# A change to a kernel

A Trainium2 kernel in raw Bass. Each change is traced through the code before it is run; then its result is given, and at the end why.

## The inputs

From the reference program:

~~~python
D_MODEL = 1024
BATCH = 1
SEQ = 1024
DEPTH = 1
CHUNK = 64
WINDOW = 128
WIN_CHUNKS = WINDOW // CHUNK
A_HEADS = 8
A_KV_HEADS = 2
A_HEAD_DIM = 64
A_GROUP = A_HEADS // A_KV_HEADS
B_HEADS = 8
B_Q_RANK = 256
B_KV_RANK = 128
B_NOPE_DIM = 64
B_ROPE_DIM = 32
B_V_DIM = 64
B_QK_DIM = B_NOPE_DIM + B_ROPE_DIM
ROPE_THETA = 10000.0
Q_BLOCK = 128
D_FF = 4 * D_MODEL
N_BRANCH = 2
EPS = 1e-6
A_Q_COLS = A_HEADS * A_HEAD_DIM
A_KV_COLS = A_KV_HEADS * A_HEAD_DIM
GATE_COLS = N_BRANCH * D_MODEL
COL_SIZES = [A_Q_COLS, A_KV_COLS, A_KV_COLS, B_Q_RANK, B_KV_RANK, B_ROPE_DIM, GATE_COLS]
COL_SPLITS = [int(v) for v in np.cumsum(COL_SIZES)[:-1]]
IN_COLS = int(sum(COL_SIZES))
A_OUT = A_HEADS * A_HEAD_DIM
B_OUT = B_HEADS * B_V_DIM
kernel_name = "hybrid_swa_sink_mla_gated_block"
_drawn_inputs = setup_inputs
def setup_inputs(seed: int = 0) -> dict:
    key = jax.random.key(seed)
    ks = jax.random.split(key, 24)
    f32 = jnp.float32
    def nrm(k, shape, scale):
        return jax.random.normal(k, shape, f32) * scale
    def gain(k, dim):
        return 1.0 + 0.02 * jax.random.normal(k, (DEPTH, dim), f32)
    offs = jax.random.randint(ks[1], (BATCH, 1), 0, 64, dtype=jnp.int32) * CHUNK
    positions = (offs + jnp.arange(SEQ, dtype=jnp.int32)[None, :]).astype(jnp.int32)
    return {
        "x": nrm(ks[0], (BATCH, SEQ, D_MODEL), 1.0),
        "positions": positions,
        "g_mix": gain(ks[2], D_MODEL),
        "w_in": nrm(ks[3], (DEPTH, D_MODEL, IN_COLS), D_MODEL ** -0.5),
        "b_gate": nrm(ks[4], (DEPTH, GATE_COLS), 0.1),
        "g_qa": gain(ks[5], A_HEAD_DIM),
        "g_ka": gain(ks[6], A_HEAD_DIM),
        "sinks_a": nrm(ks[7], (DEPTH, A_HEADS), 0.5),
        "g_cq": gain(ks[8], B_Q_RANK),
        "g_ckv": gain(ks[9], B_KV_RANK),
        "w_uq": nrm(ks[10], (DEPTH, B_Q_RANK, B_HEADS * B_QK_DIM), B_Q_RANK ** -0.5),
        "w_ukv": nrm(ks[11], (DEPTH, B_KV_RANK, B_HEADS * (B_NOPE_DIM + B_V_DIM)), B_KV_RANK ** -0.5),
        "g_qb": gain(ks[12], B_QK_DIM),
        "g_kb": gain(ks[13], B_QK_DIM),
        "w_branch_a": nrm(ks[14], (DEPTH, A_OUT, D_MODEL), A_OUT ** -0.5),
        "w_branch_b": nrm(ks[15], (DEPTH, B_OUT, D_MODEL), B_OUT ** -0.5),
        "w_out": nrm(ks[16], (DEPTH, D_MODEL, D_MODEL), D_MODEL ** -0.5),
        "g_mlp": gain(ks[17], D_MODEL),
        "w_ff1": nrm(ks[18], (DEPTH, D_MODEL, D_FF), D_MODEL ** -0.5),
        "w_ff2": nrm(ks[19], (DEPTH, D_FF, D_MODEL), D_FF ** -0.5),
    }
def setup_inputs(seed=0):
    import zlib
    import numpy as np
    out = dict(_drawn_inputs(seed))
    spreads = {}
    factors = {'g_mix': 8.0,
     'b_gate': 8.0,
     'g_qa': 8.0,
     'g_ka': 8.0,
     'sinks_a': 8.0,
     'g_cq': 8.0,
     'g_ckv': 8.0,
     'g_qb': 8.0,
     'g_kb': 8.0,
     'g_mlp': 9.264}
    for name, (base, spread) in spreads.items():
        noise = np.random.default_rng([zlib.crc32(name.encode()), seed]).standard_normal(out[name].shape)
        drawn = base * np.exp(spread * noise) if base else spread * noise
        out[name] = __import__('jax').numpy.asarray(drawn.astype(out[name].dtype))
    for name, factor in factors.items():
        out[name] = (out[name] * factor).astype(out[name].dtype)
    return out
~~~

## The kernel

This version passes the check below. Parts that the changes do not touch are left out, as marked.

~~~python
from contextlib import ExitStack
import numpy as np
import concourse.bass as bass
from concourse import mybir
F32 = mybir.dt.float32
F32R = mybir.dt.float32r
I32 = mybir.dt.int32
ACT = mybir.ActivationFunctionType
ALU = mybir.AluOpType
AX = mybir.AxisListType
P = 128
S = 1024
D = 1024
T = S // P
KD = D // P
HALF = S // 2
# ... lines 17 to 21 left out
B_HEADS, NOPE, ROPE, V_DIM = 8, 64, 32, 64
QK = NOPE + ROPE
RH = ROPE // 2
B_GROUP = 2
B_GROUPS = B_HEADS // B_GROUP
# ... lines 27 to 30 left out
R_CQ, R_CKV, R_KR, R_END = 0, 256, 384, 416
# ... lines 32 to 43 left out
Q_BLOCK = 4
BLOCKS = B_HEADS * T // Q_BLOCK
HEAD_SLOTS = Q_BLOCK + T
N_SLOTS = B_HEADS * HEAD_SLOTS
P_RING = 3
S_RING = 2
KQ_RING = 4
SC_RING = 3
BW_RING = 4
POINTS = 4
# ... lines 54 to 61 stand in the diff
PI_A = float(np.float32(6.28125))
PI_B = float(np.float32(np.round((TWO_PI - PI_A) * 2 ** 20) / 2 ** 20))
PI_C = float(np.float32(TWO_PI - PI_A - PI_B))
ROUND = float(1.5 * 2 ** 23)
SIN_MAX = 3.1415925
def build(nc, x, positions, g_mix, w_in, b_gate, g_qa, g_ka, sinks_a, g_cq, g_ckv,
          w_uq, w_ukv, g_qb, g_kb, w_branch_a, w_branch_b, w_out, g_mlp, w_ff1, w_ff2, out):
    x_d = x[0].rearrange("(t p) d -> t p d", p=P)
    out_d = out[0].rearrange("(t p) d -> t p d", p=P)
    w_in_d, w_uq_d, w_ukv_d = w_in[0], w_uq[0], w_ukv[0]
    w_out_d, w1_d, w2_d = w_out[0], w_ff1[0], w_ff2[0]
    with ExitStack() as ctx:
# ... lines 74 to 100 left out
        b_ss = const("b_ss", [P, T, 2 * B_GROUP])
        b_ms = const("b_ms", [P, T, 2 * B_GROUP])
        b_rstd = const("b_rstd", [P, T, 2 * B_GROUP])
# ... lines 104 to 109 left out
        b_nmax = const("b_nmax", [P, 2, Q_BLOCK])
        b_part = const("b_part", [P, 2, 2])
        b_sum = const("b_sum", [P, 2, Q_BLOCK])
        b_rsum = const("b_rsum", [P, 2, Q_BLOCK])
# ... lines 114 to 116 left out
        for t_ in (ident, b_gate_c, g_qa_c, g_ka_c, gqk_a, g_cq_c, g_ckv_c, g_qb_c, g_kb_c,
                   gqk_b, g_qr, g_kr, sink_r, pos_i, pos_c, inv_f, minus_half, x_ss, x_ms, x_rstd, z_ss, z_ms,
                   z_rstd, b_ss, b_ms, b_rstd, cos_t, sin_t, kr_rot, a_nmax, a_sum, a_rsum, b_nmax, b_part, b_sum,
                   b_rsum, probe):
# ... lines 121 to 125 left out
        def place(name, kib, shape, dt=F32):
            pad = int(kib * 1024) - used
            with nc.sbuf_tensor("pad_" + name, [P, pad // 4], F32):
                with nc.sbuf_tensor(name, shape, dt) as t_:
                    return t_
# ... lines 131 to 153 left out
        ptA = [place(f"ptA{i}", 132.75 + 2 * i, [P, 2, A_GROUP, CHUNK]) for i in range(2)]
        v_even = place("v_even", 136.75, [P, T, A_KV * A_DIM])
        cqT = place("cqT", 140.75, [P, 2, S])
        ckvT = place("ckvT", 148.75, [P, S])
        pos_row_i = place("pos_row_i", 140.75, [P, S], I32)
        pos_row = place("pos_row", 144.75, [P, CHUNK + S])
        yTa = place("yTa", 161, [P, 4, S])
        w_at = [189, 191.5]
        wuq = [place(f"wuq{i}", w_at[i], [P, 2, B_GROUP * QK]) for i in range(2)]
# ... lines 163 to 169 stand in the diff
        qT_hi = [place(f"qT_hi{i}", kq_at[i], [P, S], F32R) for i in range(KQ_RING)]
        qT_lo = [place(f"qT_lo{i}", kq_at[i] + 4, [P, S], F32R) for i in range(KQ_RING)]
        kT_hi = [place(f"kT_hi{i}", kq_at[i] + 8, [P, S], F32R) for i in range(KQ_RING)]
        kT_lo = [place(f"kT_lo{i}", kq_at[i] + 12, [P, S], F32R) for i in range(KQ_RING)]
        p_diag = [place(f"p_diag{i}", 40 + 2 * i, [P, HALF]) for i in range(Q_BLOCK)]
        p_full = [place(f"p_full{i}", 48 + 2 * i, [P, HALF]) for i in range(P_RING)]
        r_row = [place(f"r_row{i}", 54 + 2 * i, [P, HALF]) for i in range(2)]
        y_raw = [place(f"y_raw{i}", 58 + 2 * i, [P, HALF]) for i in range(2)]
        yT_hi = [place(f"yT_hi{j}", (72, 76, 80, 84, 88, 128, 136, 140.75)[j], [P, S], F32R) for j in range(8)]
# ... lines 179 to 202 left out
        gate_d = nc.dram_tensor("gate_store", (2 * KD, P, S), F32, kind="Internal").ap()
        r_d = nc.dram_tensor("r_store", (2, P, Q_BLOCK), F32, kind="Internal").ap()
        PS = ctx.enter_context(nc.psum_tensor("PS", [P, 8, 512], F32))
# ... lines 206 to 230 left out
        gate_stored = [sem(f"gate_stored{i}") for i in range(2)]
# ... lines 232 to 267 left out
        nmax_ready = sem("nmax_ready")
        nmax_landed = [sem(f"nmax_landed{i}") for i in range(2)]
        st_done = sem("st_done")
# ... lines 271 to 274 left out
        rsum_b_ready = sem("rsum_b_ready")
        r_stored = sem("r_stored")
# ... lines 277 to 283 left out
        proj_done = sem("proj_done")
        proj_act_read = sem("proj_act_read")
        proj_dve_read = sem("proj_dve_read")
# ... lines 287 to 293 left out
        qk_ready = sem("qk_ready")
# ... lines 295 to 346 left out
        def wait_small_read(eng, n):
            if n in A_BY_ACT:
                eng.wait_ge(aT_act_ready, A_BY_ACT.index(n) + 1)
            else:
                eng.wait_ge(aT_dve_ready, A_BY_DVE.index(n) + 1)
# ... lines 352 to 380 left out
        def slot(t):
            h, r = t // HEAD_SLOTS, t % HEAD_SLOTS
            half, kt = (0, r) if r < Q_BLOCK else (1, r - Q_BLOCK)
            return h, half, kt, P * max(0, kt - Q_BLOCK * half)
        def block_end(u):
            return HEAD_SLOTS * (u // 2) + (Q_BLOCK if u % 2 == 0 else HEAD_SLOTS)
        def diagonal(t):
            h, half, kt, c0 = slot(t)
            return kt >= Q_BLOCK * half
        def p_tile(t):
            h, half, kt, c0 = slot(t)
            return p_diag[kt - Q_BLOCK * half] if diagonal(t) else p_full[(Q_BLOCK * h + kt) % P_RING]
        def p_tile_before(t):
            h, half, kt, c0 = slot(t)
            if diagonal(t):
                return t - T if half else t - Q_BLOCK
            n = Q_BLOCK * h + kt - P_RING
            return HEAD_SLOTS * (n // Q_BLOCK) + Q_BLOCK + n % Q_BLOCK
        def prep_bank(g, p):
            return 7 if p % 2 else 4
        APPROX = {1: 0, 2: 1, 4: 2, 5: 3, 7: 4, 8: 5, 10: 6, 11: 7}
        CHUNKS_OF = tuple((n, c) for n in range(T) for c in range(0, (n + 1) * P, HALF))
        N_CHUNKS = len(CHUNKS_OF)
        def chunk(a):
            n, c = CHUNKS_OF[a % N_CHUNKS]
            return a // N_CHUNKS, n, c, min(HALF, (n + 1) * P - c)
        def chunk_at(t):
# ... lines 408 to 417 stand in the diff
        def a_step(p):
            return p - A_AT if 0 <= p - A_AT < N_A + 3 else None
# ... lines 420 to 435 stand in the diff
                return [(1, p) for p in range(2 * T) if FIRST[p] == r]
            if h > 2 * (B_GROUPS - 2):
                return []
            g = (h + 3) // 2
            return [(g, (0 if h % 2 else T) + p) for p in range(T) if EVEN[p] == r]
        n_const = [0]
        block = ctx.enter_context(nc.Block())
        @block.sync
        def _(sp):
# ... lines 445 to 465 left out
            with nc.allow_non_contiguous_dma(reason="gains and biases, a few KiB in all"):
# ... lines 467 to 475 left out
                load(g_qr[:, :], g_qb[0:1, NOPE:QK].partition_broadcast(P))
                load(g_kr[:, :], g_kb[0:1, NOPE:QK].partition_broadcast(P))
# ... lines 478 to 485 left out
                             w_in_d[:, Z_COLS + u * P:Z_COLS + (u + 1) * P].rearrange("(k p) n -> p k n", p=P)
                             ).then_inc(graw_landed[u % 2], 16)
            def group_load(g):
                s = g % 2
                sp.dma_start(wuq[s][:, :, :], w_uq_d[:, g * B_GROUP * QK:(g + 1) * B_GROUP * QK].rearrange(
                    "(k p) n -> p k n", p=P)).then_inc(wb_landed[s], 16)
                sp.dma_start(wukv[s][:, :], w_ukv_d[:, g * B_GROUP * P:(g + 1) * B_GROUP * P]).then_inc(wb_landed[s], 16)
            for u in range(4):
# ... lines 494 to 500 stand in the diff
                    gate_load(u + 4)
                if u == 8:
                    sp.wait_ge(aT_done, 18)
# ... lines 504 to 520 stand in the diff
            def sum_move(u):
# ... lines 522 to 531 stand in the diff
                             ).then_inc(r_landed[s], 16)
            def branch_load(e):
                b, d = ORDER[e]
                if e >= BW_RING:
                    sp.wait_ge(bw_ready, e - BW_RING + 1)
                w = (w_branch_a, w_branch_b)[b][0]
                sp.dma_start(b_raw[e % BW_RING][:, :, :], w[:, d * P:(d + 1) * P].rearrange("(k p) n -> p k n", p=P)
                             ).then_inc(bw_landed[e % BW_RING], 16)
            def fetch_a(d):
                if d >= 4:
                    sp.wait_ge(gate_mul, ORDER.index((0, d - 4)) + 1)
                sp.dma_start(gate_a[:, d, :], gate_d[d]).then_inc(ga_landed[d % 4], 16)
            def fetch_b(d):
# ... lines 545 to 573 stand in the diff
            sp.wait_ge(yB_ready, BLOCKS)
            for d in range(4):
                fetch_b(d)
            for d in range(4, KD):
                fetch_a(d)
            for e in range(8, 12):
                branch_load(e)
            for d in range(4, KD):
                fetch_b(d)
# ... lines 583 to 622 left out
        def _(pool):
# ... lines 624 to 692 left out
            def half(n):
                return slice(4 * (n % 2), 4 * (n % 2) + 4)
            def b_power(n):
                ts = half(n)
                pool.wait_ge(b_ms_ready, n + 1)
                pool.wait_ge(proj_act_read, 4 * (n + 1))
                power(b_rstd[:, ts, :], b_ms[:, ts, :], 4 * 2 * B_GROUP, (P, 4, 2 * B_GROUP)).then_inc(b_rstd_ready, 1)
            def b_scale(n):
                ts = half(n)
                pool.wait_ge(b_rstd_ready, n + 1)
                r = b_rstd[:, ts, :].rearrange("p t (h o) -> p t h o", o=1)
                rq, rk = r[:, :, 0:B_GROUP, :], r[:, :, B_GROUP:, :]
                pool.tensor_tensor(q_nat[:, ts, :, :], q_nat[:, ts, :, :], bcast(rq, [P, 4, B_GROUP, QK]), ALU.mult
                                   ).then_inc(b_rotary, 1)
                pool.tensor_tensor(k_nat[:, ts, :, 0:NOPE], k_nat[:, ts, :, 0:NOPE],
                                   bcast(rk, [P, 4, B_GROUP, NOPE]), ALU.mult)
                kr_b = kr_rot[:, ts, :].rearrange("p t (o c) -> p t o c", o=1)
                pool.tensor_tensor(k_nat[:, ts, :, NOPE:QK], bcast(kr_b, [P, 4, B_GROUP, ROPE]),
                                   bcast(rk, [P, 4, B_GROUP, ROPE]), ALU.mult)
            def b_rotate(n):
                ts = half(n)
                q = q_nat[:, ts, :, NOPE:QK]
                gr = g_qr[:, :].rearrange("p (a o c) -> p a o c", a=1, o=1)
                pool.wait_ge(b_rotary, 3 * n + 1)
                pool.tensor_tensor(q, q, bcast(gr, [P, 4, B_GROUP, ROPE]), ALU.mult).then_inc(b_rotary, 1)
                c4 = bcast(cos_t[:, ts, :].rearrange("p t (o c) -> p t o c", o=1), [P, 4, B_GROUP, RH])
                s4 = bcast(sin_t[:, ts, :].rearrange("p t (o c) -> p t o c", o=1), [P, 4, B_GROUP, RH])
# ... lines 720 to 773 left out
            for k in range(8):
                pool.wait_ge(raw_landed[k % 2], 16 * (k // 2 + 1))
                if k == 0:
                    pool.wait_ge(st_done, N_SLOTS)
# ... lines 778 to 812 left out
        def _(act):
# ... lines 814 to 863 left out
            def gate_out(u):
                act.wait_ge(gate_done, u + 1)
                if u >= 2:
                    act.wait_ge(gate_stored[u % 2], 16 * (u // 2))
# ... lines 868 to 900 left out
            def group_act(g, p):
                m = T * g + p
                if p < T:
                    act.wait_ge(proj_done, m + 1)
                    if p == 0 and g:
                        act.wait_ge(bT_done, 8 * g)
                    act.activation(q_nat[:, p, :, :].rearrange("p h c -> p (h c)"), PS[:, prep_bank(g, p), 0:B_GROUP * QK], ACT.Copy)
                    if m:
                        act.wait_ge(b_summed, 2 * m)
                    act.activation(sqB[:, :], PS[:, prep_bank(g, p), 0:B_GROUP * (QK + P)], ACT.Square).then_inc(proj_act_read, 1)
                else:
                    hh, what, h = (p - 8) // 4, (p // 2) % 2, (B_GROUP * g + p % 2) % KQ_RING
                    cols = slice(hh * HALF, (hh + 1) * HALF)
                    act.wait_ge(bT_done, 8 * g + p - 7)
                    if p == T and g >= 2:
                        act.wait_ge(st_done, HEAD_SLOTS * (2 * g - 2))
                    if what == 0:
                        act.activation(qT_hi[h][0:QK, cols], PS[0:QK, prep_bank(g, p), :], ACT.Copy, scale=gqk_b[0:QK, 0:1]
                                       ).then_inc(qk_hi_done, 1)
                    else:
                        act.activation(kT_hi[h][0:QK, cols], PS[0:QK, prep_bank(g, p), :], ACT.Copy).then_inc(qk_hi_done, 1)
# ... lines 922 to 938 left out
            for p in range(4 * POINTS, 2 * KD * POINTS):
                if p % POINTS == POINTS - 1:
                    gate_out(p // POINTS)
                for n in small_at(p):
                    if n in A_BY_ACT:
                        small_read(n)
                k = a_step(p)
                if k is not None and 2 <= k < N_A + 2:
                    pt_out(k - 2)
                if k is not None and k < N_A:
# ... lines 949 to 954 stand in the diff
                before = p_tile_before(t)
                if before >= 0:
                    act.wait_ge(slot_done, before + 1)
                p, sc = p_tile(t), PS[:, 2 + t % S_RING, :]
                if diagonal(t):
                    act.activation(p[0:CHUNK, c0:c0 + CHUNK], sc[0:CHUNK, c0:c0 + CHUNK], ACT.Exp)
                    act.activation(p[:, c0 + CHUNK:HALF], sc[:, c0 + CHUNK:HALF], ACT.Exp).then_inc(p_ready, 1)
                else:
                    act.activation(p[:, :], sc, ACT.Exp).then_inc(p_ready, 1)
            def y_out(u):
                odd = (u // 2) % 2
                act.wait_ge(slot_done, block_end(u))
# ... lines 967 to 969 left out
                if odd:
                    act.activation(dst[0:1, :], src[V_DIM:V_DIM + 1, :], ACT.Copy)
                    act.activation(dst[V_DIM:P, :], src[0:V_DIM, :], ACT.Copy).then_inc(y_raw_ready, 1)
                else:
                    act.activation(dst[0:V_DIM + 1, :], src[0:V_DIM + 1, :], ACT.Copy).then_inc(y_raw_ready, 1)
            def y_high(u):
                h, half = u // 2, u % 2
                rows, cols = slice(V_DIM * (h % 2), V_DIM * (h % 2) + V_DIM), slice(half * HALF, (half + 1) * HALF)
                act.wait_ge(y_normed, u + 1)
                act.activation(yT_hi[4 + h // 2][rows, cols], y_raw[u % 2][rows, :], ACT.Copy).then_inc(yB_hi_done, 1)
            for t in range(N_SLOTS):
                exp_b(t)
                for g, p in preparations(t):
                    group_act(g, p)
# ... lines 984 to 992 stand in the diff
                act.activation(mT_hi[:, d, :], gate_b[:, d, :], ACT.Copy).then_inc(mT_hi_done, 1)
            def x2_square(t):
                act.wait_ge(xr_added, T + t + 1)
                act.activation(x_norm[:, t, :], xr[:, t, :], ACT.Square, accum_out=x_ss[:, t:t + 1]).then_inc(x2_squared, 1)
            def h2T_high(t):
                for a in range(2):
                    act.wait_ge(x2T_done, 2 * t + a + 1)
                    act.activation(h2T_hi[:, 4 * a:4 * a + 4, t * P:(t + 1) * P],
# ... lines 1001 to 1032 left out
        def _(pe):
# ... lines 1034 to 1040 left out
            def transpose_tiles(bank, tiles, rows=P):
                ins = None
                for i, ap in enumerate(tiles):
# ... lines 1044 to 1073 left out
                if t + 1 < T:
                    x_transposes(t + 1)
                z_tile(0, t)
            for c in range(1, Z_CHUNKS):
                for t in range(T):
                    z_tile(c, t)
            halves = [lambda m: m[:, 0:HALF], lambda m: m[:, HALF:S]]
            pe.wait_ge(z_evac, Z_CHUNKS * T)
            def small_transpose(n):
# ... lines 1083 to 1090 stand in the diff
                if n < 12 and j < 4:
                    tiles = [Zq[:, t, j * P:(j + 1) * P] for t in ts]
                elif n < 12:
                    tiles = [k_dup[:, t, j - 4, :, :].rearrange("p a b -> p (a b)") for t in ts]
                elif j < 2:
                    tiles = [Zr[:, t, R_CQ + j * P:R_CQ + (j + 1) * P] for t in ts]
                else:
                    tiles = [Zr[:, t, R_CKV:R_KR] for t in ts]
                transpose_tiles(small_bank(n), tiles).then_inc(aT_done, 1)
            def group_step(g, p):
                m, bank = T * g + p, prep_bank(g, p)
                back = 2
                if p < back:
                    if g:
                        pe.wait_ge(qk_ready, 8 * g - 1 + p)
                    elif p == 0:
                        pe.wait_ge(pt0_ready, N_A)
                    else:
                        pe.wait_ge(y_ready, N_A)
                elif p - back < T:
                    pe.wait_ge(proj_act_read, m - back + 1)
                    pe.wait_ge(proj_dve_read, m - back + 1)
                else:
                    pe.wait_ge(qk_ready, 8 * g + p - back - 7)
                if p < T:
                    rows = slice(p * P, (p + 1) * P)
                    if p == 0:
                        pe.wait_ge(wb_landed[g % 2], 32 * (g // 2 + 1))
                    for c in range(2):
                        pe.matmul(PS[:, bank, 0:B_GROUP * QK], cqT[:, c, rows], wuq[g % 2][:, c, :],
                                  start=c == 0, stop=c == 1)
                    pe.matmul(PS[:, bank, B_GROUP * QK:B_GROUP * (QK + P)], ckvT[:, rows], wukv[g % 2][:, :],
                              start=True, stop=True).then_inc(proj_done, 1)
                else:
                    hh, what, h = (p - 8) // 4, (p // 2) % 2, p % 2
                    if p % 4 == 0:
                        pe.wait_ge(b_normed, 2 * g + hh + 1)
                    src = (q_nat, k_nat)[what]
                    transpose_tiles(bank, [src[:, 4 * hh + i, h, :] for i in range(4)], QK).then_inc(bT_done, 1)
# ... lines 1130 to 1161 left out
                if k >= 1:
                    pe.wait_ge(y_ready, k)
                if k == 0:
                    pe.wait_ge(v_even_ready, 2)
                    pe.wait_ge(v_pad_ready, 1)
                for c, keys in enumerate((v_even[:, m, :], Zv[:, m, :])):
                    ins = pe.matmul(PS[:, 7, 256 * c:256 * c + 256], keys,
                                    ptA[s][:, c, :, :].rearrange("p g q -> p (g q)"), start=True, stop=True)
                ins.then_inc(pv_done, 1)
# ... lines 1171 to 1178 stand in the diff
                    pe.wait_ge(approx_read, a - 1)
                pe.matmul(PS[:, a % 2, 0:w], q[0:QK, n * P:(n + 1) * P], k[0:QK, c:c + w], start=True, stop=True
                          ).then_inc(approx_done, 1)
            def scores_t(t):
                h, half, kt, c0 = slot(t)
                s = h % KQ_RING
                keys, cols = slice(kt * P, (kt + 1) * P), slice(half * HALF + c0, (half + 1) * HALF)
                if t == 0:
                    pe.wait_ge(k_one_ready, KQ_RING)
                if kt == 0:
                    u = 2 * h + half
                    pe.wait_ge(nmax_landed[u % 2], 16 * Q_BLOCK * (u // 2 + 1))
# ... lines 1191 to 1193 left out
                pe.matmul(out, kT_hi[s][0:QK + 1, keys], qT_hi[s][0:QK + 1, cols], start=True, stop=False)
                pe.matmul(out, kT_hi[s][0:QK, keys], qT_lo[s][0:QK, cols], start=False, stop=False)
                pe.matmul(out, kT_lo[s][0:QK, keys], qT_hi[s][0:QK, cols], start=False, stop=True
                          ).then_inc(st_done, 1)
            def values_t(t):
                h, half, kt, c0 = slot(t)
                u, g = 2 * h + half, h // B_GROUP
                last = t + 1 == block_end(u)
# ... lines 1202 to 1208 left out
                out = PS[0:V_DIM + 1, 5 + u % 2, :]
                if t == 0:
                    pe.wait_ge(p_zero_ready, Q_BLOCK)
                ins = pe.matmul(out[:, c0:HALF], vB[g % 3][:, kt, h % B_GROUP, :], p_tile(t)[:, c0:HALF],
# ... lines 1213 to 1226 left out
            for p in range(2 * KD * POINTS):
# ... lines 1228 to 1232 left out
                    if 2 <= k < N_A + 2:
                        p_transposes(k - 2, 0)
                    if k < N_A:
                        scores(k)
                    if k >= 3:
                        values(k - 3)
                    if 2 <= k < N_A + 2:
                        p_transposes(k - 2, 1)
                for q in first_group(p):
# ... lines 1242 to 1247 stand in the diff
                    values_t(t - 2)
                a = chunk_at(t)
                if a is not None:
                    approx(a)
                for g, p in preparations(t):
                    group_step(g, p)
            values_t(N_SLOTS - 2)
            values_t(N_SLOTS - 1)
            def branch(e):
                b, d = ORDER[e]
                pe.wait_ge(bw_ready, e + 1)
                if e == 0:
                    pe.wait_ge(yA_split, 4)
                    pe.wait_ge(approx_read, N_CHUNKS * B_HEADS)
                elif e == 1:
                    pe.wait_ge(p_ready, N_SLOTS)
                elif e == 2:
                    pe.wait_ge(qk_ready, T * B_GROUPS)
                    pe.wait_ge(y_raw_ready, BLOCKS - 1)
                elif e == 3:
                    pe.wait_ge(y_raw_ready, BLOCKS)
                else:
                    pe.wait_ge(gate_mul, e - 3)
                if (b, d) == (1, 0):
                    pe.wait_ge(yB_ready, BLOCKS)
# ... lines 1273 to 1352 left out
        def _(dve):
# ... lines 1354 to 1385 left out
            link(dve, dve.memset(gqk_b[:, :], QK ** -0.5))
# ... lines 1387 to 1405 left out
            def z_sums(i, first):
                for s in range(2):
                    t = 2 * i + s
                    dve.wait_ge(z_squared, 2 * (t + 1))
                    dve.tensor_reduce(z_ss[:, t, 0:ST_CQ], sq_q[:, :].rearrange("p (h c) -> p h c", c=A_DIM), AX.X,
                                      ALU.add).then_inc(z_summed, 1)
                    for st, a, b in ((ST_CQ, R_CQ, R_CKV), (ST_CKV, R_CKV, R_KR), (ST_KR, R_KR, R_END)):
                        dve.tensor_reduce(z_ss[:, t, st:st + 1], sq_r[:, a:b], AX.X, ALU.add
# ... lines 1414 to 1464 left out
                    dve.wait_ge(dist_act_done, 1)
                dst, gain = small_transposed(n)
                if gain is None:
                    dve.tensor_copy(dst, PS[:, small_bank(n), :]).then_inc(aT_dve_ready, 1)
                else:
                    dve.tensor_scalar(dst, PS[:, small_bank(n), :], gain, None, ALU.mult).then_inc(aT_dve_ready, 1)
            def group_vec(g, p):
                m = T * g + p
# ... lines 1473 to 1482 stand in the diff
                    if p == 0 and g < 3:
                        dve.memset(vB[g][:, :, :, V_DIM:V_DIM + 1], 1.0).then_inc(v_one_ready, 1)
                    dve.tensor_copy(k_nat[:, p, :, 0:NOPE], kv[:, :, 0:NOPE])
# ... lines 1486 to 1491 stand in the diff
                    dve.tensor_reduce(b_ss[:, p, B_GROUP:],
                                      sqB[:, nq:].rearrange("p (h c) -> p h c", c=P)[:, :, 0:NOPE],
                                      AX.X, ALU.add).then_inc(b_summed, 1)
                else:
                    hh, what, h = (p - 8) // 4, (p // 2) % 2, (B_GROUP * g + p % 2) % KQ_RING
                    cols = slice(hh * HALF, (hh + 1) * HALF)
                    dve.wait_ge(qk_hi_done, 8 * g + p - 7)
                    if what == 0:
                        dve.scalar_tensor_tensor(out=qT_lo[h][0:QK, cols], in0=PS[0:QK, prep_bank(g, p), :], scalar=gqk_b[0:QK, 0:1],
                                                 in1=qT_hi[h][0:QK, cols], op0=ALU.mult, op1=ALU.subtract
                                                 ).then_inc(qk_ready, 1)
                    else:
                        dve.tensor_tensor(kT_lo[h][0:QK, cols], PS[0:QK, prep_bank(g, p), :], kT_hi[h][0:QK, cols], ALU.subtract
                                          ).then_inc(qk_ready, 1)
                if p % 4 == 3 and p < T:
                    n, ts = 2 * g + p // 4, slice(p - 3, p + 1)
                    dve.wait_ge(b_summed, 2 * (m + 1))
                    link(dve, dve.tensor_tensor(b_ss[:, ts, B_GROUP:], b_ss[:, ts, B_GROUP:],
                                                bcast(z_ss[:, ts, ST_KR:ST_KR + 1], [P, 4, B_GROUP]), ALU.add))
                    if n >= 2:
                        dve.wait_ge(b_rstd_ready, n - 1)
                    dve.tensor_scalar(b_ms[:, ts, :], b_ss[:, ts, :], 1.0 / QK, EPS, ALU.mult, ALU.add
                                      ).then_inc(b_ms_ready, 1)
            def maxima(k):
# ... lines 1516 to 1530 left out
                dve.tensor_reduce(a_nmax[:, s, :], sc[:, :, 0:WIN + 1], AX.X, ALU.max, negate=True
# ... lines 1532 to 1540 left out
            def row_max(a):
                h, n, c, w = chunk(a)
                u, i = 2 * h + n // Q_BLOCK, n % Q_BLOCK
                dve.wait_ge(approx_done, a + 1)
                if u >= 2 and i == 0 and c == 0:
                    dve.wait_ge(nmax_landed[u % 2], 16 * Q_BLOCK * (u // 2))
                sc = PS[:, a % 2, 0:w]
                if c + w == (n + 1) * P:
                    link(dve, dve.memset(sc[0:CHUNK, w - CHUNK:w], -MASKED))
                out = b_nmax[:, u % 2, i:i + 1]
                if n < Q_BLOCK:
                    dve.tensor_reduce(out, sc, AX.X, ALU.max, negate=True).then_inc(approx_read, 1)
                else:
                    half = c // HALF
# ... lines 1555 to 1561 stand in the diff
                    dve.wait_ge(r_stored, 16 * (u - 1))
                dve.reciprocal(b_rsum[:, u % 2, :], b_sum[:, u % 2, :]).then_inc(rsum_b_ready, 1)
            def block_rows(u):
                h, half = u // 2, u % 2
                return slice(V_DIM * (h % 2), V_DIM * (h % 2) + V_DIM), slice(half * HALF, (half + 1) * HALF)
            def y_norm(u):
                rows, _ = block_rows(u)
                dve.wait_ge(r_landed[u % 2], 16 * (u // 2 + 1))
                dve.tensor_tensor(y_raw[u % 2][rows, :], y_raw[u % 2][rows, :], r_row[u % 2][rows, :], ALU.mult
                                  ).then_inc(y_normed, 1)
# ... lines 1572 to 1577 left out
            for p in range(2 * KD * POINTS):
# ... lines 1579 to 1584 left out
                        row_sum(k - 1)
                    if k < N_A:
                        maxima(k)
                    if k >= 3:
                        outputs(k - 3)
                for q in first_group(p):
                    group_vec(0, q)
                if p == PROJ_AT + T:
                    for i in range(2):
# ... lines 1594 to 1599 stand in the diff
            for i in range(Q_BLOCK):
                dve.memset(p_diag[i][CHUNK:P, i * P:i * P + CHUNK], 0.0).then_inc(p_zero_ready, 1)
            for t in range(N_SLOTS):
                a = chunk_at(t)
                if a is not None:
                    row_max(a)
# ... lines 1606 to 1619 stand in the diff
                b, d = ORDER[e]
                g = (gate_a, gate_b)[b][:, d, :]
                dve.wait_ge(branch_done, e + 1)
                dve.wait_ge((ga_landed, gb_landed)[b][d % 4], 16 * (d // 4 + 1))
                dve.tensor_tensor(g, pair(2 * (e % 4)), g, ALU.mult).then_inc(gate_mul, 1)
                if b:
                    dve.wait_ge(gate_mul, e + 1)
                    dve.tensor_tensor(g, gate_a[:, d, :], g, ALU.add).then_inc(merged_ready, 1)
            def merged_low(d):
# ... lines 1629 to 1700 left out
~~~

## The check

Each version is built for the chip and then run in the instruction-level simulator with its race detector on. The run must end, and the outputs must be finite and agree with the reference within bounds. A version can fail by a data race, a semaphore race, a deadlock, NaN or inf, wrong values, a read of memory that it has not written, or a refusal by the build. The simulator fills memory that was never written with NaN and refuses most reads of bytes that still belong to an earlier tile. The race detector takes semaphore waits and drains, with what follows from them, as order. Queue order serves between TensorE's matmuls and transposes, except in the row-tile case below; on another engine it does not order a compute instruction's write after an earlier compute instruction's read, whatever the distance. It also counts as data races, when nothing orders them, two engines on one PSUM bank and 32-partition quadrant, reads included; two matmuls from different row tiles of one tiling mode into one bank and quadrant; and two Pool instructions in which different Q7 cores both read or both write the same 16 partitions, the cores being counted from each operand's start partition. A wait on an engine's compute instruction covers its earlier compute instructions. Most reads of SBUF or PSUM bytes last written under another tensor's name are refused, padding included.

## Change 1, to the kernel above

~~~diff
--- before.py
+++ after.py
@@ -54,8 +54,9 @@
 SMALL_AT = 18
 A_AT = 28
 PROJ_AT = 47
-TURN_AT = 56
-SHIFT_AT = 60
+TURNS = {55: (8, 9), 56: (10, 11), 58: (12, 13), 59: (14, 15)}
+SHIFTS = {57: (0, 1), 58: (2, 3), 60: (4, 5), 61: (6, 7), 62: (8, 9), 63: (10, 11)}
+SECOND = {60: (0,), 61: (1,), 62: (2,), 63: (3,)}
 SLOPES = [float(2.0 ** (-8.0 * (h + 1) / A_HEADS)) for h in range(A_HEADS)]
 INV_FREQ = (np.float32(10000.0) ** (-np.arange(RH, dtype=np.float32) / np.float32(RH))).tolist()
 TWO_PI = 2.0 * np.pi
@@ -163,7 +164,7 @@
         wukv = [place(f"wukv{i}", w_at[i] + 1.5, [P, B_GROUP * (NOPE + V_DIM)]) for i in range(2)]
         sqB = place("sqB", 194, [P, B_GROUP * (QK + NOPE + V_DIM)])
         rtmp = [place(f"rtmp{i}", 199.875 + 0.5 * i, [P, 4, B_GROUP, RH]) for i in range(4)]
-        vB = [place(f"vB{i}", (195.75, 62, 66.25)[i], [P, T, B_GROUP, V_DIM + 1]) for i in range(3)]
+        vB = [place(f"vB{i}", (195.75, 202, 66.25)[i], [P, T, B_GROUP, V_DIM + 1]) for i in range(3)]
         q_nat = place("q_nat", 177, [P, T, B_GROUP, QK])
         k_nat = place("k_nat", 183, [P, T, B_GROUP, QK])
         kq_at = (96, 112, 8, 24)
@@ -408,10 +409,10 @@
             h, r = t // HEAD_SLOTS, t % HEAD_SLOTS
             return N_CHUNKS * (h + 1) + r if h + 1 < B_HEADS else None
         def gate_pair(u):
-            return 0 if u in (1, 3) else 5
-        SMALL_BANKS = (0, 1, 2, 3, 4, 7)
+            return 0 if u in (1, 3, 5) else 5
+        SMALL_BANKS = (2, 3, 4, 7)
         def small_bank(n):
-            return SMALL_BANKS[n % 6]
+            return SMALL_BANKS[n % 4]
         def small_at(p):
             n = 2 * (p - SMALL_AT)
             return [m for m in (n, n + 1) if 0 <= m < 18]
@@ -420,16 +421,15 @@
         def first_group(p):
             if 0 <= p - PROJ_AT < T:
                 return [p - PROJ_AT]
-            if 0 <= p - TURN_AT < T // 2:
-                return [T + 2 * (p - TURN_AT), T + 2 * (p - TURN_AT) + 1]
-            return []
+            return list(TURNS.get(p, ()))
         def first_chunks(p):
-            q = p - SHIFT_AT
-            return [3 * q, 3 * q + 1, 3 * q + 2] if 0 <= q < N_CHUNKS // 3 else []
+            return list(SHIFTS.get(p, ()))
+        def second_group(p):
+            return list(SECOND.get(p, ()))
         ORDER = ((0, 0), (0, 1), (0, 2), (0, 3), (1, 0), (0, 4), (1, 1), (0, 5), (1, 2), (0, 6), (1, 3), (0, 7),
                  (1, 4), (1, 5), (1, 6), (1, 7))
         EVEN = (0, 1, 3, 4, 6, 7, 9, 10)
-        FIRST = (0, 1, 2, 2, 3, 3, 4, 5, 7, 8, 8, 9, 10, 10, 11, 11)
+        FIRST = (-1, -1, -1, -1, 0, 1, 2, 3, 5, 6, 6, 7, 9, 10, 10, 11)
         def preparations(t):
             h, r = t // HEAD_SLOTS, t % HEAD_SLOTS
             if h == 0:
@@ -494,7 +494,7 @@
                 gate_load(u)
             sp.wait_ge(z_tile_done, Z_CHUNKS * T)
             sp.dma_start(pos_row_i[:, :], positions[0:1, :].partition_broadcast(P)).then_inc(pos_landed, 16)
-            for u in range(2 * KD):
+            def gate_store(u):
                 sp.wait_ge(gate_ready, u + 1)
                 sp.dma_start(gate_d[u], gate[u % 2][:, :]).then_inc(gate_stored[u % 2], 16)
                 if u + 4 < 2 * KD:
@@ -504,17 +504,22 @@
                     sp.wait_ge(aT_dve_ready, 1)
                     group_load(0)
                     group_load(1)
-            def nmax_move(u):
-                h, half = u // 2, u % 2
+            def nmax_move(h, *tiles):
                 with nc.allow_non_contiguous_dma(reason="128 numbers from a column to a row"):
-                    for i in range(Q_BLOCK):
-                        n = Q_BLOCK * half + i
+                    for n in tiles:
+                        half, i = n // Q_BLOCK, n % Q_BLOCK
                         if half == 0:
                             sp.wait_ge(approx_read, N_CHUNKS * h + i + 1)
                         else:
                             sp.wait_ge(nmax_ready, Q_BLOCK * h + i + 1)
-                        sp.dma_start(qT_hi[h % KQ_RING][QK:QK + 1, n * P:(n + 1) * P].bitcast(F32), b_nmax[:, u % 2, i:i + 1]
-                                     ).then_inc(nmax_landed[u % 2], 16)
+                        sp.dma_start(qT_hi[h % KQ_RING][QK:QK + 1, n * P:(n + 1) * P].bitcast(F32), b_nmax[:, half, i:i + 1]
+                                     ).then_inc(nmax_landed[half], 16)
+            for u in range(2 * KD - 2):
+                gate_store(u)
+            nmax_move(0, 0, 1, 2, 3)
+            gate_store(2 * KD - 2)
+            nmax_move(0, 4, 5, 6, 7)
+            gate_store(2 * KD - 1)
             def sum_row(u):
                 r = 0 if (u // 2) % 2 else V_DIM
                 return y_raw[u % 2][r:r + 1, :]
@@ -522,10 +527,11 @@
                 sp.wait_ge(y_raw_ready, u + 1)
                 sp.dma_start(b_sum[:, u % 2, :], sum_row(u).rearrange("o (p t) -> o p t", t=Q_BLOCK)
                              ).then_inc(sum_landed[u % 2], 16)
+            def reciprocal_store(u):
+                sp.wait_ge(rsum_b_ready, u + 1)
+                sp.dma_start(r_d[u % 2], b_rsum[:, u % 2, :]).then_inc(r_stored, 16)
             def reciprocal_spread(u):
                 s, r = u % 2, V_DIM * ((u // 2) % 2)
-                sp.wait_ge(rsum_b_ready, u + 1)
-                sp.dma_start(r_d[s], b_rsum[:, s, :]).then_inc(r_stored, 16)
                 sp.wait_ge(r_stored, 16 * (u + 1))
                 sp.dma_start(r_row[s][r:r + V_DIM, :],
                              r_d[s].rearrange("p t -> (p t)").rearrange("(o q) -> o q", o=1).partition_broadcast(V_DIM)
@@ -545,29 +551,43 @@
                 if d >= 4:
                     sp.wait_ge(gate_mul, ORDER.index((1, d - 4)) + 1)
                 sp.dma_start(gate_b[:, d, :], gate_d[KD + d]).then_inc(gb_landed[d % 4], 16)
-            nmax_move(0)
-            nmax_move(1)
             for h in range(B_HEADS):
+                more = h + 1 < B_HEADS
                 if h < 2:
                     sp.wait_ge(proj_done, T * (h + 1))
                     group_load(h + 2)
                 if h == 1:
                     for e in range(BW_RING):
                         branch_load(e)
+                if more:
+                    nmax_move(h + 1, 0, 1, 2)
+                if h:
+                    sum_move(2 * h - 1)
+                if more:
+                    nmax_move(h + 1, 3)
+                if h:
+                    reciprocal_store(2 * h - 1)
+                if more:
+                    nmax_move(h + 1, 4)
+                if h:
+                    reciprocal_spread(2 * h - 1)
                 sum_move(2 * h)
-                if h + 1 < B_HEADS:
-                    nmax_move(2 * h + 2)
+                if more:
+                    nmax_move(h + 1, 5)
+                reciprocal_store(2 * h)
+                if more:
+                    nmax_move(h + 1, 6)
                 reciprocal_spread(2 * h)
-                if h + 1 < B_HEADS:
-                    nmax_move(2 * h + 3)
-                else:
-                    for b in range(2):
-                        sp.wait_ge(gate_stored[b], 16 * KD)
-                    sp.wait_ge(st_done, N_SLOTS)
-                    for d in range(3):
-                        fetch_a(d)
-                sum_move(2 * h + 1)
-                reciprocal_spread(2 * h + 1)
+                if more:
+                    nmax_move(h + 1, 7)
+            for b in range(2):
+                sp.wait_ge(gate_stored[b], 16 * KD)
+            sp.wait_ge(st_done, N_SLOTS)
+            for d in range(3):
+                fetch_a(d)
+            sum_move(BLOCKS - 1)
+            reciprocal_store(BLOCKS - 1)
+            reciprocal_spread(BLOCKS - 1)
             fetch_a(3)
             for e in range(BW_RING, 8):
                 branch_load(e)
@@ -949,6 +969,8 @@
                     exps_a(k)
                 for q in first_group(p):
                     group_act(0, q)
+                for q in second_group(p):
+                    group_act(1, q)
             def exp_b(t):
                 h, half, kt, c0 = slot(t)
                 act.wait_ge(st_done, t + 1)
@@ -984,9 +1006,10 @@
                 for u in range(BLOCKS):
                     if t == block_end(u) + 2:
                         y_out(u)
-                    if t == block_end(u) + 7:
+                    if t == block_end(u) + 9:
                         y_high(u)
             y_out(BLOCKS - 1)
+            y_high(BLOCKS - 2)
             y_high(BLOCKS - 1)
             for d in range(KD):
                 act.wait_ge(merged_ready, d + 1)
@@ -1083,8 +1106,8 @@
                 if n == 0:
                     pe.wait_ge(z_normed, 5 * T)
                     pe.wait_ge(gate_ready, 4)
-                if n >= 6:
-                    wait_small_read(pe, n - 6)
+                if n >= 4:
+                    wait_small_read(pe, n - 4)
                 h = n // 6 if n < 12 else (n - 12) // 3
                 j = n % 6 if n < 12 else n % 3
                 ts = range(4 * h, 4 * h + 4)
@@ -1171,8 +1194,8 @@
             def approx(a):
                 h, n, c, w = chunk(a)
                 q, k = qT_hi[h % KQ_RING], kT_hi[h % KQ_RING]
-                if n == 0 and h % B_GROUP == 0:
-                    pe.wait_ge(qk_ready, T * (h // B_GROUP + 1))
+                if c == 0 and n % Q_BLOCK == 0 and h % B_GROUP == 0:
+                    pe.wait_ge(qk_ready, T * (h // B_GROUP) + (Q_BLOCK if n == 0 else T))
                 if a == 0:
                     pe.wait_ge(max_ready, N_A)
                 if a >= 2:
@@ -1242,6 +1265,8 @@
                     group_step(0, q)
                 for a in first_chunks(p):
                     approx(a)
+                for q in second_group(p):
+                    group_step(1, q)
             for t in range(N_SLOTS):
                 scores_t(t)
                 if t >= 2:
@@ -1473,10 +1498,9 @@
                 if p < T:
                     kv = PS[:, prep_bank(g, p), B_GROUP * QK:B_GROUP * (QK + P)].rearrange("p (h c) -> p h c", c=P)
                     dve.wait_ge(proj_done, m + 1)
-                    dve.wait_ge(proj_act_read, m + 1)
                     if p == 0 and g:
                         dve.wait_ge(bT_done, 8 * g)
-                    if p == 0 and g == 1:
+                    if p == 0 and g == 2:
                         dve.wait_ge(gate_done, 2 * KD)
                     if p == 0 and g >= 3:
                         dve.wait_ge(slot_done, 2 * HEAD_SLOTS * (g - 2))
@@ -1486,6 +1510,7 @@
                     dve.tensor_copy(vB[g % 3][:, p, :, 0:V_DIM], kv[:, :, NOPE:P]).then_inc(proj_dve_read, 1)
                     if p == 0 and g:
                         dve.wait_ge(b_ms_ready, 2 * g)
+                    dve.wait_ge(proj_act_read, m + 1)
                     nq = B_GROUP * QK
                     dve.tensor_reduce(b_ss[:, p, 0:B_GROUP], sqB[:, 0:nq].rearrange("p (h c) -> p h c", c=QK),
                                       AX.X, ALU.add).then_inc(b_summed, 1)
@@ -1555,7 +1580,7 @@
                     dve.tensor_reduce(b_part[:, n % 2, half:half + 1], sc, AX.X, ALU.max, negate=True).then_inc(approx_read, 1)
                     if half:
                         dve.wait_ge(approx_read, a + 1)
-                        dve.tensor_tensor(out, b_part[:, n % 2, 0:1], b_part[:, n % 2, 1:2], ALU.min).then_inc(nmax_ready, 1)
+                        dve.tensor_reduce(out, b_part[:, n % 2, :], AX.X, ALU.min).then_inc(nmax_ready, 1)
             def sum_reciprocal(u):
                 dve.wait_ge(sum_landed[u % 2], 16 * (u // 2 + 1))
                 if u >= 2:
@@ -1594,6 +1619,8 @@
                         dve.memset(kT_hi[i][QK:QK + 1, :].bitcast(F32), 1.0).then_inc(k_one_ready, 1)
                 for a in first_chunks(p):
                     row_max(a)
+                for q in second_group(p):
+                    group_vec(1, q)
             dve.wait_ge(gate_done, 2 * KD)
             for i in range(2, KQ_RING):
                 dve.memset(kT_hi[i][QK:QK + 1, :].bitcast(F32), 1.0).then_inc(k_one_ready, 1)
@@ -1606,14 +1633,15 @@
                 for g, p in preparations(t):
                     group_vec(g, p)
                 for u in range(BLOCKS):
-                    if t == block_end(u) + 4:
+                    if t == block_end(u) + 5:
                         sum_reciprocal(u)
-                    if t == block_end(u) + 6:
+                    if t == block_end(u) + 9:
                         y_norm(u)
-                    if t == block_end(u) + 8:
+                    if t == block_end(u) + 10:
                         y_low(u)
+            y_norm(BLOCKS - 2)
+            sum_reciprocal(BLOCKS - 1)
             y_low(BLOCKS - 2)
-            sum_reciprocal(BLOCKS - 1)
             y_norm(BLOCKS - 1)
             y_low(BLOCKS - 1)
             def gate_multiply(e):
~~~

### Trace

1. The diff in order.
 - Constants: `TURN_AT`/`SHIFT_AT` become the tables `TURNS`, `SHIFTS` and `SECOND`.
 - `vB1` moves from 62 to 202 KiB.
 - `gate_pair` puts gate 5 on pair 0. `SMALL_BANKS` shrinks to (2, 3, 4, 7).
 - `first_group`, `first_chunks`, new `second_group`, new `FIRST`.
 - SP: `gate_store`, `nmax_move(h, *tiles)` interleaved with the last gate stores, `reciprocal_store` split off, new head loop.
 - ACT: `group_act(1, q)` early; `y_high` at +9; `y_high(BLOCKS - 2)` in the tail.
 - PE: small wait at n-4; `approx` waits per half; `group_step(1, q)` early.
 - DVE `group_vec`: the `proj_act_read` wait moves below the two copies; the `gate_done` wait moves to g == 2.
 - DVE `row_max`: `tensor_reduce` with min. Reciprocal, norm and low move to +5, +9, +10, with a new tail.

2. Tables. `FIRST` holds -1 for p 0..3, and `SECOND` runs those at points 60..63, so group 1 covers 0..15 once each. `TURNS` covers 8..15 once. `SHIFTS` covers chunks 0..11, and N_CHUNKS = 4·1 + 4·2 = 12. Nothing is dropped or doubled.

3. `vB1` space. A tile is 8·2·65·4 = 4160 bytes, so it spans 202 to 206.0625 KiB, below the 208 KiB usable. `rtmp3` ends at 201.875 and `vB0` at 199.8125. Other tenants above 202 stand in omitted lines, so only the visible neighbours are cleared.

4. Small banks. Does any transpose meet gate 5 on banks 0 and 1? Small transposes run at points 18 to 26 on banks 2, 3, 4, 7; gate 5 covers points 20..23. They are disjoint. Reuse of a bank is n to n-4, and `wait_small_read(pe, n - 4)` matches the four-bank ring. The gate-bank waits are in omitted lines.

5. `approx` readiness. Chunk 0 at point 57 waits qk_ready >= 4. Points 55 and 56 turn p = 8..11: q then k, both heads, first half. Tiles n = 0..3 read only columns below 512, so four suffice. At n = 4, c = 0 the wait becomes 8, supplied by points 58 and 59. For h = 2 the waits are 12, then 16. This closes.

6. SP order at the end of the gates. Stores 0..13, then tiles 0..3 (chunks 0..3, points 57 and 58), store 14 (point 59), tiles 4..7 (chunks up to 11 at point 63), store 15. Can `gate_out(15)` be held? It waits gate_stored[1] >= 112, met by store 13, which SP issued before any tile move. No cycle.

7. `nmax_landed`. Could head h+1's increments satisfy head h's wait? Its tile 0 needs an `approx` that PE issues after `scores_t(12h)` has waited for 64(h+1). For half 1, `scores_t(12h+4)` precedes chunk 4 in the same trip, and `row_max` also waits for the earlier 64(h+1). Closed. b_nmax indexed by `half` equals the old u % 2.

8. SP head loop for a middle h = 3. Tiles 0..2 of head 4 finish at t = 38; `sum_move(5)` needs y_out(5) at t = 38; tile 3 at 39; DVE reciprocal(5) at 41; tile 4 at chunk 5, t = 41; spread(5); `sum_move(6)` after y_out(6) at 42; tile 5 at 43; y_norm(5) then reciprocal(6) at 45. Each SP wait is supplied before the DVE trip needing the reply. On `r_stored`, spread(u) waits 16(u+1) before the next store, so two stores never overlap. r_d and r_row reuse follow y_norm(u-2), which precedes reciprocal(u) on DVE and is covered by `rsum_b_ready`.

9. Tail. In the loop, t = 93 holds reciprocal(14), y_norm(13) and y_high(13); t = 94 holds y_low(13). Afterwards come y_norm(14), reciprocal(15), y_low(14), y_norm(15), y_low(15). ACT does y_out(15), y_high(14), y_high(15). Block 14 is normalised before its y_high, so there is no cycle.

10. `row_max` minimum. `b_part[:, n % 2, :]` is [P, 2] reduced over X into [P, 1], after `dve.wait_ge(approx_read, a + 1)`. That wait covers both half results, and the minimum of negated maxima is correct. The slot is rewritten at n+2, after n+1's own wait, which covers this read.

11. `group_vec`, p < T. ACT for tile m waits `proj_done` m+1, then reads `PS[:, prep_bank(g, p), 0:B_GROUP * QK]` with Copy, then reads columns 0..447 of that bank with Square, incrementing `proj_act_read`. DVE now waits `proj_done` m+1 only, then runs `tensor_copy(k_nat..., kv[:, :, 0:NOPE])` and the vB copy, where kv is columns 192..447 of the same `prep_bank(g, p)`. The `proj_act_read` m+1 wait now comes after both.

12. Does another wait order the two? Take g = 0, p = 0 at point 47: bank 4, all 128 partitions, proj_done = 1. ACT has no preceding wait on DVE for m = 0 (`if m:` skips it). DVE's g conditions skip at g = 0; only the vB memset stands before the copies. For p = 1, bank 7, ACT waits b_summed 2 between Copy and Square, and DVE's b_summed for m = 0 precedes its tile 1 copies, so it does not order them. For g = 1, p = 0, both wait only bT_done 8. Nothing orders the ACT reads of the bank against the DVE reads. The Trainium skill's PSUM page says ScalarE-read with VectorE-read on one bank × quadrant raises `PSUM_COLLISION`, whatever the columns. The check counts reads as well.

13. PE's reuse of the bank waits both `proj_act_read` and `proj_dve_read`, so PE is safe; that does not separate the two readers.

14. Weighing. SP order, semaphore counts and the tail close. The shared-bank reads are unordered at every projection tile from point 47 onward, on any schedule. The omitted tenants above 202 KiB remain an unproved lesser risk. The forecast is a PSUM bank conflict between ACT and DVE, reported as a data race at group 0's first tile.

Verdict before the run: it fails with a data race (chance of passing: 3 in 100).

### Result

The version failed with a data race.

~~~text
PsumBankConflict: PSUM bank conflict (core 0): Activation READ(PS) and the earlier DVE READ(PS) both use PSUM bank 4, partitions 0-31, and nothing orders them: the earlier instruction is DVE instruction #315 and engine Activation is only synchronized with DVE instructions through #310.
Prior Instruction I-8103 : DVE TensorCopy out=[dt.float32@vB0_set:[[1040, 128], [65, 2], [1, 64]]] in=[dt.float32@PS_set+2304:[[4096, 128], [128, 2], [1, 64]]]  update:S[proj_dve_read]++1
Current Instruction I-1706 : ACT Activation wait:S[proj_done]>=1 out=[dt.float32@q_nat_set:[[1536, 128], [1, 192]]] in=[dt.float32@PS_set+2048:[[4096, 128], [1, 192]], 0, 1, 0] func=ActivationFunctionType.Copy 
~~~

## Trying a fix

Steps 11 and 12 found this fault. Bank 4 is group 0, tile 0: I-1706 is the Activation `Copy` into `q_nat`, and I-8103 is DVE's copy into `vB0`. The `proj_act_read` wait must again precede both DVE copies.

~~~diff
--- before.py
+++ after.py
@@ -1499,4 +1499,5 @@
                     kv = PS[:, prep_bank(g, p), B_GROUP * QK:B_GROUP * (QK + P)].rearrange("p (h c) -> p h c", c=P)
                     dve.wait_ge(proj_done, m + 1)
+                    dve.wait_ge(proj_act_read, m + 1)
                     if p == 0 and g:
                         dve.wait_ge(bT_done, 8 * g)
@@ -1511,5 +1512,4 @@
                     if p == 0 and g:
                         dve.wait_ge(b_ms_ready, 2 * g)
-                    dve.wait_ge(proj_act_read, m + 1)
                     nq = B_GROUP * QK
                     dve.tensor_reduce(b_ss[:, p, 0:B_GROUP], sqB[:, 0:nq].rearrange("p (h c) -> p h c", c=QK),
~~~

The increment on `Square` covers the earlier ACT `Copy`, so both ACT reads end before either DVE copy, in every projection tile. No cycle arises: `Square` of tile m waits only for sums of tile m-1. The early group 1 and the new SP order recount without a cycle. What remains is whatever the first fault hid, mostly in left-out lines: other tenants above 202 KiB and the waits on banks 0 and 1. Chance of passing: 82 in 100.

The patched version passed the check.

The run confirms that the restored order closes the race and that no second fault shows in the simulator; the patched version was not run on a chip. It cures the fault. It gives up the moved wait, and so the overlap of DVE's copies with ACT's reads; the rest of the change stays. "must again precede both DVE copies" is too strong: ACT waiting on `proj_dve_read` could also order the readers.

## Why change 1 failed

The rule goes by bank and 32-partition quadrant, reads included. It is in the stated check and in the Trainium skill's PSUM page, which measured ScalarE-read with VectorE-read, disjoint columns included, as `PSUM_COLLISION` with mostly wrong data. Before the change, the wait above the copies kept these lines apart. A chip would be harmed whenever the reads overlap in time; this kernel was not run on one.

The trace in hindsight. The trace's forecast was right; steps 11 and 12 decided it.

Step 12 is false in "both wait only bT_done 8": at g = 1, p = 0 both also wait `proj_done` 9, and ACT waits `b_summed` 16 before its Square. None of these orders DVE's copies after ACT's reads, so the finding stands.

Steps 3 and 4 rested partly on left-out lines: tenants above 202 KiB and the gate-bank waits. The patched version keeps `vB1` at 202 and the four-bank ring and passes, which settles both for the simulator, along with the SP order, the `nmax_landed` counts and the tail of steps 6 to 9.

To carry over. When a wait is moved down past instructions on one engine, check whether those instructions read or write a PSUM bank and quadrant that the awaited engine is also reading or writing, and whether another wait still orders the two. Disjoint columns and read-only access do not make the overlap legal.
